# A change to a kernel

A Trainium2 kernel in raw Bass. Each change is traced through the code before it is run; then its result is given, and at the end why.

## The inputs

From the reference program:

~~~python
D_MODEL = 1024
BATCH = 1
SEQ = 256
DEPTH = 2
DEC_BATCH = 8
DEC_SEQ = 1
PAST_LEN = 2048
PAGE_SIZE = 128
N_EVEN = (DEPTH + 1) // 2
N_ODD = DEPTH // 2
SSD_HEAD_DIM = 64
SSD_HEADS = 16
D_SSD = SSD_HEADS * SSD_HEAD_DIM
SSD_GROUPS = 4
SSD_HEADS_PER_GROUP = SSD_HEADS // SSD_GROUPS
SSD_STATE = 128
SSD_CONV = 4
SSD_CHUNK = 128
SSD_CONV_DIM = D_SSD + 2 * SSD_GROUPS * SSD_STATE
DT_MIN = 0.001
DT_MAX = 0.1
GMLP_CHUNK = 128
GMLP_GROUPS = 8
D_GMLP = D_MODEL
GMLP_GROUP_DIM = D_GMLP // GMLP_GROUPS
IN_DIM = D_SSD + SSD_CONV_DIM + SSD_HEADS + 2 * D_GMLP
MIX_DIM = D_SSD + D_GMLP
D_CONF = D_MODEL
CONF_KERNEL = 31
D_FF = 2816
N_EXPERTS = 8
TOP_K = 2
RMS_EPS = 1e-6
LN_EPS = 1e-5
kernel_name = "hybrid_ssd_gmlp_conformer_moe_step"
~~~

The reference program's inputs, by name, type and shape:

~~~text
x_prompt: float32 [1, 256, 1024]
x_sample: float32 [8, 1, 1024]
state_ssm: float32 [1, 8, 16, 64, 128]
state_ssd_conv: float32 [1, 8, 3, 2048]
state_conf_conv: float32 [1, 8, 30, 1024]
norm_mix_even: float32 [1, 1024]
w_in_even: float32 [1, 1024, 5136]
ssd_conv_w: float32 [1, 4, 2048]
ssd_conv_b: float32 [1, 2048]
ssd_dt_bias: float32 [1, 16]
ssd_a_log: float32 [1, 16]
ssd_d: float32 [1, 16]
ssd_norm: float32 [1, 1024]
gmlp_ln_g: float32 [1, 1024]
gmlp_ln_b: float32 [1, 1024]
gmlp_w_s: float32 [1, 8, 128, 128]
gmlp_b_s: float32 [1, 8, 128]
w_out_even: float32 [1, 2048, 1024]
norm_ffn_even: float32 [1, 1024]
ffn_w_gate: float32 [1, 1024, 2816]
ffn_w_up: float32 [1, 1024, 2816]
ffn_w_down: float32 [1, 2816, 1024]
norm_mix_odd: float32 [1, 1024]
conf_w1: float32 [1, 1024, 2048]
conf_b1: float32 [1, 2048]
conf_dw_w: float32 [1, 31, 1024]
conf_dw_b: float32 [1, 1024]
conf_ln_g: float32 [1, 1024]
conf_ln_b: float32 [1, 1024]
conf_w2: float32 [1, 1024, 1024]
conf_b2: float32 [1, 1024]
norm_ffn_odd: float32 [1, 1024]
moe_router: float32 [1, 1024, 8]
moe_w_gate: float32 [1, 8, 1024, 2816]
moe_w_up: float32 [1, 8, 1024, 2816]
moe_w_down: float32 [1, 8, 2816, 1024]
final_norm: float32 [1024]
~~~

## The kernel

This version passes the check below. Parts that the changes do not touch are left out, as marked.

~~~python
from contextlib import ExitStack
import concourse.bass as bass
from concourse import mybir
F32 = mybir.dt.float32
I32 = mybir.dt.int32
ALU = mybir.AluOpType
ACT = mybir.ActivationFunctionType
AX = mybir.AxisListType
P = 128
D = 1024
DC = D // P
TP = 256
TS = 8
T = TP + TS
BLK = 3
ROWS = (P, P, TS)
XBC = 16
HEADS = 16
HD = 64
GR = 4
NST = 128
FF = 2816
FC = FF // P
EXP = 8
FIRST_EXPERT = 0
SEQ_RANK = (0, 2, 4, 3, 5, 1, 6, 7)
SEQ_CAP = (64, 96, 64, 96, 64, 128, 64, 64)
STATIC = 7
XROUNDS = 4
PIECES = 24
RING_PIECES = 12
RING_COLS = 33792
UPS = DC
DOWNS = 2 * DC
SEGS = ((0, 3), (3, 6), (6, 9), (9, 11))
WIDE = [P * (b1 - b0) for b0, b1 in SEGS]
HALF = 11 * P
CUT = 510
GATE_BANKS = {64: (0, 1, 2, 3), 96: (6, 7, 0, 1, 2, 3), P: (0, 1, 2, 6, 7, 3)}
UP_BANKS = {64: (6, 7, 0, 1), 96: (6, 7, 0, 1, 2, 3), P: (0, 1, 2, 6, 7, 3)}
FULLS = {cap: len(banks) - 1 for cap, banks in GATE_BANKS.items()}
HTK = (0, 2, 4, 1, 3, 5)
def exits(cap):
    if cap == 64:
        return [(k, 0, P, 0, P * b0, b1 - b0, 0, P, 0) for k, (b0, b1) in enumerate(SEGS)]
    if cap == 96:
        out = [(0, 0, P, 1, 0, 3, 0, P, 0), (1, 0, 64, 1, WIDE[0], 3, 0, P, 0), (1, 64, P, 1, WIDE[0], 2, 0, P, 0)]
        return out + [(2 + k, 0, P, 0, P * b0, b1 - b0, 0, P, 0) for k, (b0, b1) in enumerate(SEGS)]
    out = []
    for r in range(2):
        for b0, b1 in SEGS:
            nb, q0 = b1 - b0, 0
            while q0 < P:
                j, at = divmod(P * b0 + nb * q0, CUT)
                q1 = min(P, q0 + (CUT - at) // nb)
                out.append((3 * r + j, 0, P, r, P * b0, nb, q0, q1, at))
                q0 = q1
    return out
EXITS = {cap: exits(cap) for cap in (64, 96, P)}
def turns(cap):
    if cap == 64:
        return [(UP_BANKS[64][k], k + 1, 0) for k in range(4)]
    if cap == 96:
        return [(6, 1, 0), (7, 3, 0)] + [(k, 4 + k, 0) for k in range(4)]
    return [(0, 2, 0), (1, 4, 0), (2, 6, 0), (6, 8, 0), (7, 10, 0), (3, 12, 0), (0, 6, 1), (1, 12, 2)]
TURNS = {cap: turns(cap) for cap in (64, 96, P)}
TURNS_FIRST = {64: 2, 96: 3, P: 6}
TURNS_OF_DOWN = {64: (1, 2, 3, 4), 96: (3, 4, 5, 6), P: (5, 5, 6, 8)}
def piece_table():
    cols = [2816] * DOWNS + [D * (b1 - b0) for b0, b1 in SEGS for _ in range(2)]
    at, starts = 0, []
    for n in range(PIECES):
        at = 0 if n == RING_PIECES else at
        starts.append(at)
        at += cols[n]
        assert at <= RING_COLS
    before = [range(RING_PIECES, PIECES) if n < RING_PIECES else range(RING_PIECES) for n in range(PIECES)]
    last = [max(m for m in before[n] if starts[m] < starts[n] + cols[n] and starts[n] < starts[m] + cols[m])
            for n in range(PIECES)]
    slots = list(range(RING_PIECES))
    for n in range(RING_PIECES, PIECES):
        slots.append(min(m for m in range(RING_PIECES) if last[m] >= n and m not in slots[RING_PIECES:]))
        assert slots[n] <= last[n]
    return cols, starts, last, slots
COLS, STARTS, LAST_OVER, PIECE_SLOT = piece_table()
EARLY = (7, 0, 1, 6, 8, 2, 3, 4, 5, 9, 10, 11)
EARLY_WAIT = {7: ("cg", 7), 1: ("taps", 4), 6: ("taps", 6), 8: ("taps", 7), 2: ("w2", 3), 4: ("w2", 7), 10: ("ht", 5)}
SLOT_SEMS = ("w_slot0", "mw1", "w_slot1", "w_small0", "w_slot2", "w_small1", "mw6", "w_slot3", "mw8", "w_small2", "mw10",
             "mw11")
KC = 31
PE_CHUNKS = (4, 5, 6, 7)
DVE_CHUNKS = (0, 1, 2, 3)
TAPS_BETWEEN = 15
MEANS_AFTER = ((), (0, 4), (1, 5), (6, 7, 2, 3))
TG = 8
CB = 32
REPL = TP + 4 * (TG - 1)
ITEMS = 1 + EXP * XROUNDS
LOADS = FF // 256
RMS_EPS = 1e-6
LN_EPS = 1e-5
NEG_BIG = -1e30
PARAMS = (("norm_mix_even", 8), ("ssd_conv_b", 16), ("ssd_norm", 8), ("gmlp_ln_g", 8), ("gmlp_ln_b", 8),
          ("norm_ffn_even", 8), ("norm_mix_odd", 8), ("conf_b1", 16), ("conf_dw_b", 8), ("conf_ln_g", 8),
          ("conf_ln_b", 8), ("conf_b2", 8), ("norm_ffn_odd", 8))
COL = {}
for _name, _n in PARAMS:
    COL[_name] = sum(n for _, n in PARAMS[:len(COL)])
PROWS = sum(n for _, n in PARAMS)
COL["ssd_conv_w"] = 128
# ... lines 111 to 113 left out
    def add(name, *drained):
        out.append((name, drained))
# ... lines 116 to 190 left out
    at = [1, 1]
    out = []
    for s in range(EXP + 1):
        cap = SEQ_CAP[min(s, EXP - 1)]
        def use(*banks):
            got = tuple(at[b - 4] if b in banks else None for b in (4, 5))
            for b in banks:
                at[b - 4] += 1
            return got
# ... lines 200 to 208 left out
USES = bank_uses()
STEP4 = USES[EXP]["start"][0] - USES[EXP - 1]["start"][0]
STEP5 = USES[EXP]["start"][1] - USES[EXP - 1]["start"][1]
ROW_BASE = [1 + sum(SEQ_CAP[:s]) for s in range(STATIC)]
YROWS = 1 + sum(SEQ_CAP[:STATIC])
PUTS = {64: 2, 96: 4, P: 1}
PUT_BASE = [16 * sum(PUTS[SEQ_CAP[k]] for k in range(s)) for s in range(EXP)]
LO_BASE = [sum(3 if SEQ_CAP[k] == 96 else 1 for k in range(s)) for s in range(EXP)]
EXIT_BASE = [sum(len(EXITS[SEQ_CAP[k]]) for k in range(s)) for s in range(EXP)]
TURN_BASE = [sum(len(TURNS[SEQ_CAP[k]]) for k in range(s)) for s in range(EXP)]
FULL_BASE = [sum(FULLS[SEQ_CAP[k]] for k in range(s)) for s in range(EXP)]
XEXITS, XTURNS, XFULLS = len(EXITS[SEQ_CAP[STATIC]]), len(TURNS[SEQ_CAP[STATIC]]), FULLS[SEQ_CAP[STATIC]]
def build(nc, i, o):
    TILES = psum_tiles()
    NUM = {name: n for n, (name, _) in enumerate(TILES)}
    RING = 7
    ctx = ExitStack()
    with ctx:
        def sb(name, cols, dt=F32, parts=P):
            return ctx.enter_context(nc.sbuf_tensor(name, [parts, cols], dt))
        sems = {}
        def sem(name):
            if name not in sems:
                sems[name] = ctx.enter_context(nc.semaphore(name))
            return sems[name]
        for _, drained in TILES:
# ... lines 235 to 246 left out
        XT = XTt[:, :].rearrange("p (c t) -> p c t", c=DC)
        H = Ht[:, :].rearrange("p (c t) -> p c t", c=DC)
# ... lines 249 to 258 left out
        def reg(at, n):
            return region[:, at:at + n]
# ... lines 261 to 267 left out
        GV = reg(8496, DC * T).rearrange("p (c t) -> p c t", c=DC)
# ... lines 269 to 286 left out
        Z = mix[:, 0:DC, :]
        U = mix[:, DC:XBC, :]
# ... lines 289 to 294 left out
        def scr(at, n):
            return ring[:, 12288 + at:12288 + at + n]
# ... lines 297 to 313 left out
        bcd = nc.dram_tensor("sample_rows", [TS, 1024], F32).ap()
        BCS = [BCr[:, :, 0:512], BCr[:, :, 512:1024], scr(0, 1024).rearrange("p (s n) -> p s n", s=2),
               big[:, 24576:25600].rearrange("p (s n) -> p s n", s=2)]
        BC_OF = (0, 1, 3, 2, 0, 1, 0, 3)
        BC_FREE = {4: 1, 5: 2, 6: 5, 7: 3}
        BC_ALL = [16 * BC_OF.count(n) for n in range(4)]
        BC_COUNT = [16 * (BC_OF[:k].count(BC_OF[k]) + 1) for k in range(TS)]
        HT = reg(0, FC * T).rearrange("p (f t) -> p f t", f=FC)
        NPE = len(PE_CHUNKS)
# ... lines 323 to 333 left out
        CC = reg(CA0 + 8240, DC * T).rearrange("p (c t) -> p c t", c=DC)
# ... lines 335 to 340 left out
        spread = [nc.dram_tensor(f"spread{n}", [P, REPL + 3], F32).ap() for n in range(NPE)]
        htok = reg(0, 3072).rearrange("p (k d) -> p k d", k=BLK)
# ... lines 343 to 356 left out
        L = rt[:, 0:24]
# ... lines 358 to 373 left out
        NT = EXP + EXP * XROUNDS + 2
# ... lines 375 to 391 left out
        LAST_BANK = ((1, 3), (0, 2), (7, 5))
# ... lines 393 to 400 left out
        xrow = reg(18112, D)
        tint = sb("tint", 10, I32, parts=1)
        rowidx = sb("rowidx", 1 + 2 * BLK, I32)
        hrows = nc.dram_tensor("hrows", [T, D], F32).ap()
        yrows = nc.dram_tensor("yrows", [YROWS, D], F32).ap()
        psum = [ctx.enter_context(nc.psum_tensor(f"ps{b}", [P, 512], F32)) for b in range(8)]
        STAT = psum[7]
        def tile(name):
            return psum[NUM[name] % RING]
        def filled(eng, name):
            eng.wait_ge(sem("psum_full"), NUM[name] + 1)
# ... lines 412 to 416 left out
        NSM = len(small_steps)
        NBIG = len(big_steps)
        LAST_TILE = [("xbc", 4 * k + 3) for k in range(4)] + [(x, 4 * k + 3) for x in "vuz" for k in range(2)]
# ... lines 420 to 423 left out
        DMAS = {"in": 1, "out": 1, "ffn": 2, "down": 1, "conf1": 2, "conf2": 1}
        STEP = {}
# ... lines 426 to 431 left out
        REP_SEMS = [(f"w_small{n}", arrived[f"w_small{n}"]) for n in range(3)] + [(f"copied{n}", BC_ALL[n]) for n in (2, 3)]
        for n in range(3):
            arrived[f"w_small{n}"] += 64
        PIECE_SEMS = [(name, arrived.get(name, 0)) for name in SLOT_SEMS]
        def piece_cols(at):
            return both[:, STARTS[at]:STARTS[at] + COLS[at]]
        for s in range(4):
# ... lines 439 to 441 left out
        def wview(step):
            n, slot, _, _ = STEP[step]
            return ring[:, 4096 * slot:4096 * (slot + 1)] if n < NSM else ring[:, 6144 * slot:6144 * (slot + 1)]
# ... lines 445 to 447 left out
        def act_view(p0, p1, r, a0, nb, q0, q1):
            return act_sb[p0:p1, r, a0:a0 + P * nb].rearrange("p (b q) -> p b q", q=P)[:, :, q0:q1]
        def exit_view(bank, p0, p1, nb, q0, q1, at):
            return psum[bank][p0:p1, at:at + nb * (q1 - q0)].rearrange("p (q b) -> p b q", b=nb)
        block = ctx.enter_context(nc.Block())
        @block.sync
        def _(sp):
# ... lines 455 to 478 left out
            for s in small_steps + big_steps:
# ... lines 480 to 508 left out
                for to, of in pieces:
                    sp.dma_start(to, of).then_inc(sem(name), 16)
                if n == 0:
                    sp.dma_start(wdt[:, 0:DC * 16].rearrange("p (c n) -> p c n", c=DC),
# ... lines 513 to 527 left out
                for d in range(4):
                    w = REPL - (d == 3)
                    sp.dma_start(rep[n][CB * d:CB * (d + 1), :, 0:w],
                                 spread[n][:, d:d + w].rearrange("(j q) t -> q j t", j=4)).then_inc(
                        sem(REP_SEMS[n][0]), 16)
            def weights_of(e):
                return tuple(i[f"moe_w_{name}"][0, e] for name in ("gate", "up", "down"))
            def load_piece(of, at):
                if at < DOWNS:
                    c = at % DC
                    dst = piece_cols(at)
                    src = of[at // DC][:, P * c:P * (c + 1), :].rearrange("a p n -> p (a n)")
                else:
                    (b0, b1), r = SEGS[(at - DOWNS) // 2], at % 2
                    dst = piece_cols(at).rearrange("p (b n) -> p b n", b=b1 - b0)
                    first = HALF * r + P * b0
                    src = of[2][:, first:first + P * (b1 - b0), :].rearrange("a (p b) n -> p (a b) n", p=P)
                sp.dma_start(dst, src).then_inc(sem(PIECE_SEMS[PIECE_SLOT[at]][0]), 32)
            def first_expert():
                of = weights_of(slice(FIRST_EXPERT, FIRST_EXPERT + 1))
                for at in EARLY:
                    if at in EARLY_WAIT:
                        filled(sp, EARLY_WAIT[at])
                    if at == 9:
                        sp.wait_ge(sem("res_ready"), 24)
                    if at == RING_PIECES - 1:
                        sp.wait_ge(sem("t_full4"), 1)
                        sp.wait_ge(sem("t_full5"), 1)
                        sp.wait_ge(sem("hrows_stored"), 64)
                    load_piece(of, at)
                for at in range(RING_PIECES, PIECES):
                    sp.wait_ge(sem("w_used"), LAST_OVER[at] + 1)
                    load_piece(of, at)
            def expert(e, seq):
                of = weights_of(bass.ds(e, 1))
                for at in range(PIECES):
                    if at >= RING_PIECES:
                        sp.wait_ge(sem("w_used"), seq * PIECES + (LAST_OVER[at] + 1))
                    else:
                        sp.wait_ge(sem("w_used"), seq * PIECES + (LAST_OVER[at] + 1 - PIECES))
                    load_piece(of, at)
            first_expert()
            sp.wait_ge(sem("ord_ready"), 1)
            def chosen(s):
                return sp.value_load(tint[0:1, s], min_val=0, max_val=EXP - 1)
            with sp.Fori(1, EXP) as s:
                expert(chosen(bass.ds(s + 2, 1)), s)
# ... lines 575 to 588 left out
        def _(pool):
            g = nc.gpsimd
            order = [0]
            def then(ins):
                order[0] += 1
                ins.then_inc(sem("pool_step"), 1)
                pool.wait_ge(sem("pool_step"), order[0])
# ... lines 596 to 623 left out
            def load_state(b):
                pool.dma_start(st[:, b % 4], sdram[:, b]).then_inc(sem(f"st_loaded{b % 4}"), 16)
# ... lines 626 to 632 left out
            def decay(b):
                pool.wait_ge(sem(f"st_loaded{b % 4}"), 16 * (b // 4 + 1))
                s = st[:, b % 4]
                g.tensor_tensor(s, s, bc(drv[:, :, 8 + b], 2, [P, DC, NST]), ALU.mult).then_inc(sem("st_decayed"), 1)
# ... lines 637 to 668 left out
            for c in range(DC):
                last = g.tensor_tensor(ctmp[:, 240 * c:240 * (c + 1)].rearrange("p (b k) -> p b k", b=TS), ccbv[:, c],
                                       bc(wt[:, c, :], 1, [P, TS, 30]), ALU.mult)
            last.then_inc(sem("conv_side"), 1)
            pool.wait_ge(sem("h_ready"), 4 * DC)
            pool.wait_ge(sem("conv_prep"), 2)
# ... lines 675 to 681 left out
            def fetch_rows(s, t):
                cap = SEQ_CAP[min(s + 1, EXP - 1)]
                pool.wait_ge(sem("rows_known"), t + (s + 1))
                if s:
                    pool.wait_ge(sem("t_full5"), t * STEP5 + (USES[s - 1]["gather"][1] + 1))
                pool.sem_inc(sem("fetch_turn"), 1)
                pool.indirect_dma_start(
                    out=xrow[0:cap, :], out_offset=None, in_=hrows[:, :],
                    in_offset=bass.IndirectOffsetOnAxis(ap=rowidx[0:cap, 0:1], axis=0)).then_inc(sem("rows_loaded"), 16)
            def fetch_results(m, k):
                n, at = ROWS[k], 1 + BLK * m + k
                if m:
                    pool.wait_ge(sem("y_added"), k + 1)
                pool.indirect_dma_start(
                    out=yback[k][0:n, :], out_offset=None, in_=yrows[:, :],
                    in_offset=bass.IndirectOffsetOnAxis(ap=rowidx[0:n, at:at + 1], axis=0)).then_inc(sem("y_back"), 16)
# ... lines 698 to 717 left out
        def _(act):
# ... lines 719 to 723 left out
            def square(k, c, SQ):
                if k == 0:
                    act.wait_ge(sem("xT_ready"), 6)
                else:
                    act.wait_ge(sem("res_ready"), 8 * (k - 1) + c + 1)
                a.activation(SQ[:, c, :], (accT if k == 3 else XT)[:, c, :], ACT.Square).then_inc(sem("sq_ready"), 1)
            def load_root_table():
                a.activation(eps[:, 2:3], eps[:, 0:1], ACT.Sqrt)
            def root(name, e):
                act.wait_ge(sem("stat_full"), STATS.index(name) + 1)
                a.activation(rstd[:, :], STAT[:, 0:T], ACT.Sqrt, scale=1.0 / D, bias=eps[:, e:e + 1]).then_inc(
                    sem("stat_read"), 1)
# ... lines 736 to 777 left out
            def sample_bc(k):
                if k == 0:
                    act.wait_ge(sem("bcd_stored"), 16)
                if k >= 4:
                    act.wait_ge(sem("sy_mul"), BC_FREE[k])
                act.dma_start(BCS[BC_OF[k]], bcd[k:k + 1, :].rearrange("a (s n) -> a s n", s=2).broadcast_to(
                    [P, 2, 512])).then_inc(sem(f"copied{BC_OF[k]}"), 16)
# ... lines 785 to 880 left out
            def replicate(n):
                c = PE_CHUNKS[n]
                act.wait_ge(sem("ca_ready"), c + 1)
                if n >= 2:
                    act.wait_ge(sem(REP_SEMS[n - 2][0]), REP_SEMS[n - 2][1] + 64)
                act.dma_start(spread[n], ca[:, c, 0:REPL + 3]).then_inc(sem(f"copied{n % 2}"), 16)
# ... lines 887 to 936 left out
            for k in range(BLK):
                act.dma_start(hrows[P * k:P * k + ROWS[k], :], htok[0:ROWS[k], k, :]).then_inc(sem("hrows_stored"), 16)
            act.dma_start(yrows[0:1, :], htok[64:65, 2, :]).then_inc(sem("hrows_stored"), 16)
            def moe_xg(cap, n4):
                act.wait_ge(sem("t_full4"), n4 + 1)
                a.activation(xg[:, 0:4, 0:cap], psum[4][:, 0:4 * cap].rearrange("p (c j) -> p c j", c=4),
                             ACT.Copy).then_inc(sem("t_free4"), 1)
            def moe_item(s, t):
                cap = SEQ_CAP[s]
                used = PIECES * s + t * PIECES
                def silu(bank, p0, p1, r, a0, nb, q0, q1, at):
                    if bank == FULLS[cap]:
                        act.wait_ge(sem("w_used"), used + UPS)
                    else:
                        act.wait_ge(sem("gate_full"), t * XFULLS + (FULL_BASE[s] + bank + 1))
                    a.activation(act_view(p0, p1, r, a0, nb, q0, q1), exit_view(GATE_BANKS[cap][bank], p0, p1, nb, q0, q1, at),
                                 ACT.Silu).then_inc(sem("moe_silu"), 1)
# ... lines 954 to 980 left out
                for n in range(TURNS_FIRST[cap], len(TURNS[cap])):
                    columns(n)
                act.wait_ge(sem("w_used"), used + PIECES)
                n = 64 if cap == 64 else P
                if s:
# ... lines 986 to 991 left out
                if s < STATIC:
# ... lines 993 to 995 left out
                    if cap == P:
                        act.dma_start(yrows[first:first + P, :], ysb[:, :]).then_inc(sem("y_put"), 16)
                    else:
                        for h in range(2):
# ... lines 1000 to 1025 left out
        def _(dve):
            v = nc.vector
            order = [0]
            def then(ins):
                order[0] += 1
                ins.then_inc(sem("dve_step"), 1)
                dve.wait_ge(sem("dve_step"), order[0])
            def after(ins):
                order[0] += 1
                ins.then_inc(sem("dve_step"), 1)
            def reach():
                dve.wait_ge(sem("dve_step"), order[0])
            def col(name, c):
                return par[:, COL[name] + c:COL[name] + c + 1]
            def norm(k, gain):
                dve.wait_ge(sem("stat_read"), STATS.index(f"norm{k}") + 1)
                then(v.reciprocal(rstd[:, :], rstd[:, :]))
                for c in range(DC):
                    v.scalar_tensor_tensor(out=H[:, c, :], in0=XT[:, c, :], scalar=col(gain, c), in1=rstd[:, :],
                                           op0=ALU.mult, op1=ALU.mult).then_inc(sem("h_ready"), 1)
# ... lines 1046 to 1050 left out
            for k in range(6):
                n = ROWS[k // 2]
                filled(dve, ("xT", k))
                src = tile(("xT", k))[:, :].rearrange("p (c t) -> p c t", c=4)[:, :, 0:n]
                v.tensor_copy(XT[:, 4 * (k % 2):4 * (k % 2) + 4, P * (k // 2):P * (k // 2) + n], src).then_inc(
                    sem("xT_ready"), 1)
            filled(dve, "par")
# ... lines 1058 to 1063 left out
            filled(dve, "cols")
            v.tensor_copy(dfe, tile("cols")[:, 0:24]).then_inc(sem("cols_ready"), 1)
            dve.wait_ge(sem("const_ready"), 1)
            then(v.tensor_reduce(mask32, ident[:, :].rearrange("p (d m) -> p m d", d=4), AX.X, ALU.add))
# ... lines 1068 to 1105 left out
            v.scalar_tensor_tensor(out=adt.rearrange("p (k h) -> p k h", k=BLK),
                                   in0=dta.rearrange("p (k h) -> p k h", k=BLK), scalar=-1.0,
                                   in1=bc(arep, 1, [P, BLK, HEADS]), op0=ALU.mult, op1=ALU.mult).then_inc(
                sem("adt_ready"), 1)
            def layer_norm_mean(name, src, dst_sem):
                dve.wait_ge(sem("stat_full"), STATS.index(name) + 1)
                v.tensor_scalar(muS[:, :], STAT[:, 0:T], 1.0 / D, None, ALU.mult).then_inc(sem("stat_read"), 1)
                dve.wait_ge(sem("stat_read"), STATS.index(name) + 1)
                for c in range(DC):
                    v.tensor_tensor(src[:, c, :], src[:, c, :], muS[:, :], ALU.subtract).then_inc(sem(dst_sem), 1)
            def layer_norm_rstd(name):
                dve.wait_ge(sem("stat_read"), STATS.index(name) + 1)
                then(v.reciprocal(rstd[:, :], rstd[:, :]))
# ... lines 1119 to 1130 left out
            def sample_in(k):
                dve.wait_ge(sem(f"copied{BC_OF[k]}"), BC_COUNT[k])
                v.tensor_tensor(
                    t2.rearrange("p (g r n) -> p g r n", g=GR, r=2),
                    bc(BCS[BC_OF[k]][:, 0].rearrange("p (g n) -> p g n", g=GR), 2, [P, GR, 2, NST]),
                    bc(sxd[:, :, k].rearrange("p (g r) -> p g r", r=2), 3, [P, GR, 2, NST]),
                    ALU.mult).then_inc(sem("t2_ready"), 1)
                dve.wait_ge(sem("t2_ready"), k + 1)
                dve.wait_ge(sem("st_decayed"), k + 1)
                now = st[:, k % 4]
                v.tensor_tensor(now, now, t2.rearrange("p (c n) -> p c n", c=DC), ALU.add).then_inc(sem("st_new"), 1)
            def sample_out(k):
                dve.wait_ge(sem("st_new"), k + 1)
                v.tensor_tensor(
                    t3.rearrange("p (g r n) -> p g r n", g=GR, r=2),
                    bc(BCS[BC_OF[k]][:, 1].rearrange("p (g n) -> p g n", g=GR), 2, [P, GR, 2, NST]),
                    st[:, k % 4].rearrange("p (g r) n -> p g r n", r=2), ALU.mult).then_inc(sem("sy_mul"), 1)
                dve.wait_ge(sem("sy_mul"), k + 1)
                then(v.tensor_reduce(sy[:, :, k], t3.rearrange("p (c n) -> p c n", c=DC), AX.X, ALU.add))
# ... lines 1150 to 1275 left out
            def inverse_root(k):
                dve.wait_ge(sem("stat_read"), STATS.index(f"norm{k}") + 1)
                then(v.reciprocal(rstd[:, :], rstd[:, :]))
            residual(0, "wo", gain="norm_ffn_even")
            inverse_root(1)
            def gated_up(f):
                filled(dve, ("fu", f))
                v.tensor_tensor(HT[:, f, :], tile(("fu", f))[:, 0:T], rstd[:, :], ALU.mult).then_inc(
                    sem("fu_scaled"), 1)
                dve.wait_ge(sem("fu_scaled"), f + 1)
                dve.wait_ge(sem("fg_ready"), f + 1)
                v.tensor_tensor(HT[:, f, :], HT[:, f, :], siluG[:, f % 2, :], ALU.mult).then_inc(sem("fh_ready"), 1)
# ... lines 1288 to 1309 left out
            def tap(chain):
# ... lines 1311 to 1315 left out
                else:
                    dve.wait_ge(sem("dve_step"), last)
                    ins = v.scalar_tensor_tensor(out=dst, in0=ca[:, c, k:k + TP], scalar=col("conf_dw_w", 8 * k + c),
                                                 in1=dst, op0=ALU.mult, op1=ALU.add)
# ... lines 1320 to 1324 left out
            def taps(limit):
                while limit and (chains or waiting):
                    while waiting and len(chains) < 2:
                        chains.append((waiting.pop(0), 0, 0))
                    chain = tap(chains.pop(0))
                    if chain[1] < KC:
                        chains.append(chain)
                    limit -= 1
            for c in range(DC):
# ... lines 1334 to 1354 left out
                if c in DVE_CHUNKS:
                    waiting.append(c)
                if c < DC - 1:
                    taps(TAPS_BETWEEN)
            taps(KC * len(DVE_CHUNKS))
            dve.wait_ge(sem("cc_samples"), DC)
            dve.wait_ge(sem("cc_conv"), len(DVE_CHUNKS))
            dve.wait_ge(sem("cc_taps"), len(PE_CHUNKS))
            layer_norm_mean("lnc_mean", CC, "cc_cent")
            dve.wait_ge(sem("cc_cent"), DC)
            layer_norm_rstd("lnc_var")
            for c in range(DC):
                v.tensor_tensor(CC[:, c, :], CC[:, c, :], rstd[:, :], ALU.mult).then_inc(sem("cc_norm"), 1)
            v.memset(htok[:, 2, :], 0.0).then_inc(sem("moe_zero"), 1)
            after(v.memset(rtok, 0.0))
            v.memset(L, 0.0).then_inc(sem("moe_zero"), 1)
# ... lines 1371 to 1407 left out
            def select(cap, at):
                for b in range(BLK):
                    ins = v.tensor_scalar(Sel[:, b, 0:cap], iota[:, 0:cap], at(b), None, ALU.is_equal)
                ins.then_inc(sem("sel_ready"), 1)
# ... lines 1412 to 1428 left out
            def moe_xg(cap, n5):
                dve.wait_ge(sem("t_full5"), n5 + 1)
                v.tensor_copy(xg[:, 4:8, 0:cap], psum[5][:, 0:4 * cap].rearrange("p (c j) -> p c j", c=4)).then_inc(
                    sem("t_free5"), 1)
# ... lines 1433 to 1469 left out
            def rows_known(s, t):
                cap = SEQ_CAP[min(s + 1, EXP - 1)]
                if s:
                    dve.wait_ge(sem("rows_loaded"), t * 16 + 16 * s)
                v.tensor_copy(rowidx[0:cap, 0:1], psum[4][0:cap, BLK * P:BLK * P + 1]).then_inc(sem("rows_known"), 1)
            def gates_turned(n4):
                dve.wait_ge(sem("t_full4"), n4 + 1)
                v.tensor_copy(SelGT[:, :], psum[4][:, 0:BLK * P]).then_inc(sem("t_free4"), 1)
# ... lines 1478 to 1509 left out
            def moe_item(s, t):
                cap = SEQ_CAP[s]
                used = PIECES * s + t * PIECES
                def multiply(n, bank, p0, p1, r, a0, nb, q0, q1, at):
                    if bank == FULLS[cap]:
                        dve.wait_ge(sem("w_used"), used + DOWNS)
                    else:
                        dve.wait_ge(sem("up_full"), t * XFULLS + (FULL_BASE[s] + bank + 1))
                    dve.wait_ge(sem("moe_silu"), t * XEXITS + (EXIT_BASE[s] + n + 1))
                    to = act_view(p0, p1, r, a0, nb, q0, q1)
                    v.tensor_tensor(to, to, exit_view(UP_BANKS[cap][bank], p0, p1, nb, q0, q1, at), ALU.mult).then_inc(
                        sem("moe_mul"), 1)
# ... lines 1522 to 1543 left out
                moe_xg(SEQ_CAP[min(s + 1, EXP - 1)], t * STEP5 + USES[s]["gather"][1])
                dve.wait_ge(sem("w_used"), used + PIECES)
                if s:
                    dve.wait_ge(sem("y_put"), PUT_BASE[s])
# ... lines 1548 to 1557 left out
                if s == STATIC:
                    dve.wait_ge(sem("banks_read"), t * 6 + 6)
                    for k in range(BLK):
                        n = ROWS[k]
                        for h in range(2):
                            dve.wait_ge(sem("psum_full"), t * 6 + (len(TILES) + 2 * k + h + 1))
                            to = sums[k][h][0:n, :]
                            v.tensor_tensor(to, to, psum[LAST_BANK[k][h]][0:n, :], ALU.add).then_inc(
                                sem("banks_read"), 1)
            def slot_of(at):
                return lambda b: ptab[:, b, at]
# ... lines 1569 to 1597 left out
        def _(pe):
            mm, tr = nc.tensor.matmul, nc.tensor.transpose
            turn = [0]
            def claim(name):
                n = turn[0]
                assert TILES[n][0] == name, (TILES[n][0], name)
                turn[0] += 1
                if n >= RING:
                    for s, value in TILES[n - RING][1]:
                        pe.wait_ge(sem(s), value)
                return psum[n % RING]
            def done(ins):
                ins.then_inc(sem("psum_full"), 1)
            def weights(step):
                _, _, name, value = STEP[step]
                pe.wait_ge(sem(name), value)
                return wview(step)
            def project(name, w, cols, nk, src, fresh=None):
                ps = claim(name)
                for c in range(nk):
                    if fresh:
                        pe.wait_ge(sem(fresh[0]), fresh[1] + c + 1)
                    ins = mm(ps[:, 0:T], w[:, c, cols:cols + P], src[:, c, :], start=c == 0, stop=c == nk - 1)
                done(ins)
            def stat(name, ready, first, SQ, c, n=DC):
                k = STATS.index(name)
                if c == 0 and k:
                    pe.wait_ge(sem("stat_read"), k)
                pe.wait_ge(sem(ready), first + c + 1)
                ins = mm(STAT[:, 0:T], ones[:, :], SQ[:, c, :], start=c == 0, stop=c == n - 1)
                if c == n - 1:
                    ins.then_inc(sem("stat_full"), 1)
            def stat_part(name, ready, SQ):
                pe.wait_ge(sem("stat_read"), STATS.index(name))
                for c in range(DC):
                    g = 32 * (c % 4)
                    pe.wait_ge(sem(ready), c + 1)
                    ins = mm(STAT[g:g + 32, 0:T], ones[:, 0:32], SQ[:, c, :], start=c < 4, stop=c >= 4)
                ins.then_inc(sem("stat_full"), 1)
            def stat_joined(name, part):
                pe.wait_ge(sem("stat_read"), STATS.index(name))
                mm(STAT[:, 0:T], ones[:, :], part, start=True, stop=True).then_inc(sem("stat_full"), 1)
            def keep_busy(n, src):
                for _ in range(n):
                    mm(STAT[:, 0:T], ident[:, :], src, start=True, stop=True)
            def stat_two(k):
                pe.wait_ge(sem("stat_read"), STATS.index(f"norm{k}"))
                pe.wait_ge(sem("sq_summed"), k)
                mm(STAT[:, 0:T], ones[:, :], SQ2[:, 0, :], start=True, stop=False)
                pe.wait_ge(sem("sq_ready"), 8 * k + DC)
                mm(STAT[:, 0:T], ones[:, :], SQ2[:, DC - 1, :], start=False, stop=True).then_inc(sem("stat_full"), 1)
            pe.wait_ge(sem("const_ready"), 1)
            for k in range(6):
# ... lines 1651 to 1657 left out
                done(ins)
            pe.wait_ge(sem("par_loaded"), 16 * (len(PARAMS) + 3))
            ps = claim("par")
            for k in range(4):
# ... lines 1662 to 1824 left out
            AHEAD = 3
# ... lines 1826 to 1893 left out
            MEAN_ORDER = sum(MEANS_AFTER, ())
# ... lines 1895 to 1941 left out
            for s in range(2):
                w = weights(("conf2", s))[:, 0:4096].rearrange("p (c n) -> p c n", c=DC)
                for j in range(4):
                    project(("w2", 4 * s + j), w, P * j, DC, CC, ("cc_ready", 0) if s + j == 0 else None)
                    for c in range(3) if 4 * s + j == 3 else range(4 * s + j - 1, 4 * s + j) if 4 * s + j > 3 else ():
                        logits(c)
            def turn_rows(name, m, k, src):
                ps = claim((name, m))
                n = ROWS[k // 2]
                for j in range(4):
                    c = 4 * (k % 2) + j
                    ins = tr(ps[0:n, P * j:P * (j + 1)], src[:, c, P * (k // 2):P * (k // 2) + n], ident[:, :])
                done(ins)
# ... lines 1955 to 1959 left out
            for m in range(1, 3):
                turn_rows("ht", m, HTK[m], H)
            pe.wait_ge(sem("stat_read"), len(STATS))
            ps = claim("rtok")
            for k in range(BLK):
# ... lines 1965 to 1972 left out
            for k in range(BLK):
                mm(ps[:, 8 * k:8 * k + 8], supper[:, :], mask[:, 8 * k:8 * k + 8], start=True, stop=k == 0)
                for b in range(k):
                    mm(ps[:, 8 * k:8 * k + 8], ones[:, :], mask[:, 8 * b:8 * b + 8], start=False, stop=b == k - 1)
            for b in range(BLK):
                ins = mm(ps[:, 24:32], ones[:, :], mask[:, 8 * b:8 * b + 8], start=b == 0, stop=b == BLK - 1)
            done(ins)
            assert turn[0] == len(TILES)
            keep_busy(3, accT[:, 0, :])
            def gather(cap, value, n4, n5, halves=(0, 1)):
                pe.wait_ge(sem("sel_ready"), value)
                for half in halves:
                    n = (n4, n5)[half]
                    if not isinstance(n, int) or n:
                        pe.wait_ge(sem(f"t_free{4 + half}"), n)
                    for c in range(4):
                        d = 4 * half + c
                        for b in range(BLK):
                            ins = mm(psum[4 + half][:, cap * c:cap * (c + 1)], htok[:, b, P * d:P * (d + 1)],
                                     Sel[:, b, 0:cap], start=b == 0, stop=b == BLK - 1)
                    ins.then_inc(sem(f"t_full{4 + half}"), 1)
            def turn_rows_in(cap, value, n4, n5, looped):
                pe.wait_ge(sem("rows_loaded"), value)
                for half, n in enumerate((n4, n5)):
                    pe.wait_ge(sem(f"t_free{4 + half}"), n)
                    for c in range(4):
                        d = 4 * half + c
                        out, rows = psum[4 + half][:, cap * c:cap * (c + 1)], xrow[0:cap, P * d:P * (d + 1)]
                        if looped:
                            ins = mm(out, rows, ident[0:cap, 0:cap], start=True, stop=True)
                        else:
                            ins = tr(out, rows, ident[0:cap, 0:cap])
                    ins.then_inc(sem(f"t_full{4 + half}"), 1)
            def row_ids(cap, chosen, n4):
                pe.wait_ge(sem("t_free4"), n4)
                pe.wait_ge(sem("sel_ready"), chosen)
                for b in range(BLK):
                    ins = mm(psum[4][0:cap, BLK * P:BLK * P + 1], Sel[:, b, 0:cap], tokid[:, b:b + 1], start=b == 0,
                             stop=b == BLK - 1)
                ins.then_inc(sem("t_full4"), 1)
            def turn_gates(value, n4):
                pe.wait_ge(sem("t_free4"), n4)
                pe.wait_ge(sem("selg_ready"), value)
                for b in range(BLK):
                    ins = tr(psum[4][:, P * b:P * (b + 1)], SelG[:, b, :], ident[:, :])
                ins.then_inc(sem("t_full4"), 1)
            def turn_sums(k, n4, n5):
                n = ROWS[k]
                for h, count in enumerate((n4, n5)):
                    pe.wait_ge(sem(f"t_free{4 + h}"), count)
                    for j in range(4):
                        ins = tr(psum[4 + h][0:n, P * j:P * (j + 1)], accT[:, 4 * h + j, P * k:P * k + n], ident[:, :])
                    ins.then_inc(sem(f"t_full{4 + h}"), 1)
            def moe_item(s, t):
                cap = SEQ_CAP[s]
                def piece(n):
                    slot = PIECE_SLOT[n]
                    loads = PIECE_SLOT.count(slot)
                    name, base = PIECE_SEMS[slot]
                    pe.wait_ge(sem(name), t * (32 * loads) + (base + 32 * (loads * s + n // RING_PIECES + 1)))
                    return piece_cols(n)
                def bank_free(up, at):
                    if s and (UP_BANKS if up else GATE_BANKS)[cap][at] in (6, 7) and (cap == 64 or not up):
                        pe.wait_ge(sem("ysb_lo"), t + LO_BASE[s])
                        pe.wait_ge(sem("ysb_hi"), t + s)
                    if up and (cap != 64 or at >= 2):
                        n = {64: (0, 0, 1, 2), 96: (1, 3, 4, 5, 6, 7), P: (2, 4, 6, 8, 10, 12)}[cap][at]
                        pe.wait_ge(sem("moe_silu"), t * XEXITS + (EXIT_BASE[s] + n))
                def chunk(up, c):
                    w = piece(UPS * up + c)
                    banks = (UP_BANKS if up else GATE_BANKS)[cap]
                    order = list(range(len(banks)))
                    if cap == 96 and not up and c < DC - 1:
                        order = order[2:] + order[:2]
                    for at in order:
                        if c == 0:
                            bank_free(up, at)
                        ps = psum[banks[at]]
                        if cap == P:
                            r, first = at // 3, CUT * (at % 3)
                            n = min(CUT, HALF - first)
                            ins = mm(ps[:, 0:n], xg[:, c, 0:P], w[:, HALF * r + first:HALF * r + first + n],
                                     start=c == 0, stop=c == DC - 1)
                        elif cap == 96 and at < 2:
                            for h in range(2):
                                k = 2 * h + at
                                for r in range(2):
                                    first = HALF * r + P * SEGS[k][0]
                                    rows = 64 * h + 32 * r
                                    ins = mm(ps[rows:rows + 32, 0:WIDE[k]], xg[:, c, 64:96],
                                             w[:, first:first + WIDE[k]], start=c == 0, stop=c == DC - 1)
                        else:
                            k = at - 2 if cap == 96 else at
                            for r in range(2):
                                first = HALF * r + P * SEGS[k][0]
                                ins = mm(ps[64 * r:64 * r + 64, 0:WIDE[k]], xg[:, c, 0:64], w[:, first:first + WIDE[k]],
                                         start=c == 0, stop=c == DC - 1)
                        if c == DC - 1 and at != order[-1]:
                            ins.then_inc(sem("up_full" if up else "gate_full"), 1)
                    ins.then_inc(sem("w_used"), 1)
                def turn_act(n):
                    bank, muls, behind = TURNS[cap][n]
                    pe.wait_ge(sem("moe_mul"), t * XEXITS + (EXIT_BASE[s] + muls))
                    if behind:
                        pe.wait_ge(sem("ht_ready"), t * XTURNS + (TURN_BASE[s] + behind))
                    if cap == P:
                        k, r = (n % 3, n // 3) if n < 6 else (3, n - 6)
                        b0, b1 = SEGS[k]
                    elif cap == 96 and n < 2:
                        b0, b1, r = 3 * n, 3 * n + 3, 1
                    else:
                        (b0, b1), r = SEGS[n - 2 if cap == 96 else n], 0
                    for b in range(b0, b1):
                        rows = 64 if cap == 96 and r and b == 5 else P
                        ins = tr(psum[bank][:, P * (b - b0):P * (b - b0) + rows], act_sb[0:rows, r, P * b:P * (b + 1)],
                                 ident[0:rows, 0:rows])
                    ins.then_inc(sem("t_act"), 1)
                def down(k):
                    b0, b1 = SEGS[k]
                    pe.wait_ge(sem("ht_ready"), t * XTURNS + (TURN_BASE[s] + TURNS_OF_DOWN[cap][k]))
                    ws = []
                    for r in range(2):
# ... lines 2095 to 2104 left out
                        if cap != 96:
                            ins.then_inc(sem("w_used"), 1)
                    if cap == 96:
                        for b in range(b0, b1):
                            for h in range(2):
                                for r in range(2):
                                    at = 64 * h + 32 * r
                                    ins = mm(psum[7][at:at + 32, :], hT32[:, k % 2, b - b0, k // 2, r, :],
                                             ws[r][:, b - b0, 512 * h:512 * (h + 1)], start=b == 0, stop=b == 10)
                        ins.then_inc(sem("w_used"), 2)
                pe.wait_ge(sem("t_free4"), t * STEP4 + ((USES[s - 1]["gather"][0] if s else 0) + 1))
                pe.wait_ge(sem("t_free5"), t * STEP5 + ((USES[s - 1]["gather"][1] if s else 0) + 1))
# ... lines 2117 to 2151 left out
            def drained(banks):
                for n in range(len(TILES) - RING, len(TILES)):
                    if n % RING in banks:
                        for s, value in TILES[n][1]:
                            pe.wait_ge(sem(s), value)
# ... lines 2157 to 2168 left out
STATS = ("norm0", "lnv_mean_part", "lnv_mean", "lnv_var_part", "lnv_var", "norm1", "norm2", "lnc_mean", "lnc_var", "norm3")
_INS = ['x_prompt', 'x_sample', 'state_ssm', 'state_ssd_conv', 'state_conf_conv', 'norm_mix_even', 'w_in_even',
# ... lines 2171 to 2174 left out
_OUTS = [("y_prompt", (1, TP, D)), ("y_sample", (TS, 1, D)), ("ssm_prompt", (1, 1, HEADS, HD, NST)),
# ... lines 2176 to 2178 left out
def kernel(**inputs):
# ... lines 2180 to 2184 left out
    arrays, ins, outs = {}, {}, {}
    for name in _INS:
        a = _np.ascontiguousarray(inputs[name])
        arrays[f"in_{name}_dram"] = a
        ins[name] = nc.dram_tensor(f"in_{name}_dram", a.shape, _mybir.dt.from_np(a.dtype), kind="ExternalInput").ap()
    for name, shape in _OUTS:
        outs[name] = nc.dram_tensor(f"out_{name}_dram", shape, _mybir.dt.float32, kind="ExternalOutput").ap()
# ... lines 2192 to 2195 left out
~~~

## The check

Each version is built for the chip and then run in the instruction-level simulator with its race detector on. The run must end, and the outputs must be finite and agree with the reference within bounds. A version can fail by a data race, a semaphore race, a deadlock, NaN or inf, wrong values, a read of memory that it has not written, or a refusal by the build. The simulator fills memory that was never written with NaN and refuses most reads of bytes that still belong to an earlier tile.

## Change 1, to the kernel above

~~~diff
--- before.py
+++ after.py
@@ -27,11 +27,12 @@
 SEQ_CAP = (64, 96, 64, 96, 64, 128, 64, 64)
 STATIC = 7
 XROUNDS = 4
-PIECES = 24
-RING_PIECES = 12
+PIECES = 16
+RING_PIECES = 6
 RING_COLS = 33792
-UPS = DC
-DOWNS = 2 * DC
+PAIRS = DC // 2
+UPS = PAIRS
+DOWNS = 2 * PAIRS
 SEGS = ((0, 3), (3, 6), (6, 9), (9, 11))
 WIDE = [P * (b1 - b0) for b0, b1 in SEGS]
 HALF = 11 * P
@@ -67,7 +68,7 @@
 TURNS_FIRST = {64: 2, 96: 3, P: 6}
 TURNS_OF_DOWN = {64: (1, 2, 3, 4), 96: (3, 4, 5, 6), P: (5, 5, 6, 8)}
 def piece_table():
-    cols = [2816] * DOWNS + [D * (b1 - b0) for b0, b1 in SEGS for _ in range(2)]
+    cols = [2 * 2816] * DOWNS + [D * (b1 - b0) for b0, b1 in SEGS for _ in range(2)]
     at, starts = 0, []
     for n in range(PIECES):
         at = 0 if n == RING_PIECES else at
@@ -79,14 +80,14 @@
             for n in range(PIECES)]
     slots = list(range(RING_PIECES))
     for n in range(RING_PIECES, PIECES):
-        slots.append(min(m for m in range(RING_PIECES) if last[m] >= n and m not in slots[RING_PIECES:]))
-        assert slots[n] <= last[n]
+        shared = [m for m in range(RING_PIECES) if m <= last[n] and last[m] >= n and m not in slots[RING_PIECES:]]
+        slots.append(min(shared) if shared else max(slots) + 1)
     return cols, starts, last, slots
 COLS, STARTS, LAST_OVER, PIECE_SLOT = piece_table()
 EARLY = (7, 0, 1, 6, 8, 2, 3, 4, 5, 9, 10, 11)
 EARLY_WAIT = {7: ("cg", 7), 1: ("taps", 4), 6: ("taps", 6), 8: ("taps", 7), 2: ("w2", 3), 4: ("w2", 7), 10: ("ht", 5)}
-SLOT_SEMS = ("w_slot0", "mw1", "w_slot1", "w_small0", "w_slot2", "w_small1", "mw6", "w_slot3", "mw8", "w_small2", "mw10",
-             "mw11")
+SLOT_SEMS = ("mw1", "mw6", "mw8", "mw10", "mw11", "w_small2", "w_slot0", "w_slot1", "w_slot2", "w_slot3")
+assert max(PIECE_SLOT) < len(SLOT_SEMS)
 KC = 31
 PE_CHUNKS = (4, 5, 6, 7)
 DVE_CHUNKS = (0, 1, 2, 3)
@@ -534,15 +535,20 @@
                 return tuple(i[f"moe_w_{name}"][0, e] for name in ("gate", "up", "down"))
             def load_piece(of, at):
                 if at < DOWNS:
-                    c = at % DC
+                    first = 2 * P * (at % PAIRS)
                     dst = piece_cols(at)
-                    src = of[at // DC][:, P * c:P * (c + 1), :].rearrange("a p n -> p (a n)")
+                    src = of[at // PAIRS][:, first:first + 2 * P, :].rearrange("a (p i) n -> p (a i n)", i=2)
                 else:
                     (b0, b1), r = SEGS[(at - DOWNS) // 2], at % 2
                     dst = piece_cols(at).rearrange("p (b n) -> p b n", b=b1 - b0)
                     first = HALF * r + P * b0
                     src = of[2][:, first:first + P * (b1 - b0), :].rearrange("a (p b) n -> p (a b) n", p=P)
                 sp.dma_start(dst, src).then_inc(sem(PIECE_SEMS[PIECE_SLOT[at]][0]), 32)
+            def load_half(of, at, half):
+                first = 2 * P * (at % PAIRS)
+                dst = piece_cols(at)[:, 2816 * half:2816 * (half + 1)]
+                src = of[at // PAIRS][:, first:first + 2 * P, :].rearrange("a (p i) n -> p i (a n)", i=2)[:, half]
+                sp.dma_start(dst, src).then_inc(sem(PIECE_SEMS[PIECE_SLOT[at]][0]), 16)
             def first_expert():
                 of = weights_of(slice(FIRST_EXPERT, FIRST_EXPERT + 1))
                 for at in EARLY:
@@ -550,11 +556,11 @@
                         filled(sp, EARLY_WAIT[at])
                     if at == 9:
                         sp.wait_ge(sem("res_ready"), 24)
-                    if at == RING_PIECES - 1:
+                    if at == 2 * RING_PIECES - 1:
                         sp.wait_ge(sem("t_full4"), 1)
                         sp.wait_ge(sem("t_full5"), 1)
                         sp.wait_ge(sem("hrows_stored"), 64)
-                    load_piece(of, at)
+                    load_half(of, at // 2, at % 2)
                 for at in range(RING_PIECES, PIECES):
                     sp.wait_ge(sem("w_used"), LAST_OVER[at] + 1)
                     load_piece(of, at)
@@ -1979,6 +1985,8 @@
             done(ins)
             assert turn[0] == len(TILES)
             keep_busy(3, accT[:, 0, :])
+            def in_pairs(rows, d):
+                return rows.rearrange("t (a p i) -> t a i p", p=P, i=2)[:, d // 2, d % 2]
             def gather(cap, value, n4, n5, halves=(0, 1)):
                 pe.wait_ge(sem("sel_ready"), value)
                 for half in halves:
@@ -1988,7 +1996,7 @@
                     for c in range(4):
                         d = 4 * half + c
                         for b in range(BLK):
-                            ins = mm(psum[4 + half][:, cap * c:cap * (c + 1)], htok[:, b, P * d:P * (d + 1)],
+                            ins = mm(psum[4 + half][:, cap * c:cap * (c + 1)], in_pairs(htok[:, b, :], d),
                                      Sel[:, b, 0:cap], start=b == 0, stop=b == BLK - 1)
                     ins.then_inc(sem(f"t_full{4 + half}"), 1)
             def turn_rows_in(cap, value, n4, n5, looped):
@@ -1997,7 +2005,7 @@
                     pe.wait_ge(sem(f"t_free{4 + half}"), n)
                     for c in range(4):
                         d = 4 * half + c
-                        out, rows = psum[4 + half][:, cap * c:cap * (c + 1)], xrow[0:cap, P * d:P * (d + 1)]
+                        out, rows = psum[4 + half][:, cap * c:cap * (c + 1)], in_pairs(xrow[0:cap, :], d)
                         if looped:
                             ins = mm(out, rows, ident[0:cap, 0:cap], start=True, stop=True)
                         else:
@@ -2039,7 +2047,8 @@
                         n = {64: (0, 0, 1, 2), 96: (1, 3, 4, 5, 6, 7), P: (2, 4, 6, 8, 10, 12)}[cap][at]
                         pe.wait_ge(sem("moe_silu"), t * XEXITS + (EXIT_BASE[s] + n))
                 def chunk(up, c):
-                    w = piece(UPS * up + c)
+                    at = UPS * up + c // 2
+                    w = (piece_cols(at) if c % 2 else piece(at))[:, 2816 * (c % 2):2816 * (c % 2 + 1)]
                     banks = (UP_BANKS if up else GATE_BANKS)[cap]
                     order = list(range(len(banks)))
                     if cap == 96 and not up and c < DC - 1:
@@ -2069,7 +2078,8 @@
                                          start=c == 0, stop=c == DC - 1)
                         if c == DC - 1 and at != order[-1]:
                             ins.then_inc(sem("up_full" if up else "gate_full"), 1)
-                    ins.then_inc(sem("w_used"), 1)
+                    if c % 2:
+                        ins.then_inc(sem("w_used"), 1)
                 def turn_act(n):
                     bank, muls, behind = TURNS[cap][n]
                     pe.wait_ge(sem("moe_mul"), t * XEXITS + (EXIT_BASE[s] + muls))
~~~

### Trace

1. The diff, hunk by hunk.
 - Constants: `PIECES` 24 to 16, `RING_PIECES` 12 to 6, `PAIRS` = 4, `UPS` = 4, `DOWNS` = 8.
 - `piece_table`: gate/up pieces are 5632 columns; the slot rule may now add slots beyond the ring.
 - `SLOT_SEMS`: ten names reordered, `w_small0` and `w_small1` dropped, an assert added.
 - `load_piece`: row pairs per partition; new `load_half`, 2816 columns, increment 16.
 - `first_expert`: twelve halves, gate at `2 * RING_PIECES - 1`.
 - New `in_pairs`, used in `gather` on `htok` and in `turn_rows_in` on `xrow`.
 - `chunk`: halves of a pair piece; `w_used` increments only on odd `c`.

2. Ring layout. Pieces 0 to 5 start at 0, 5632, 11264, 16896, 22528, 28160 and end at 33792, exactly `RING_COLS`. Pieces 6 and 7 cover 0–5632 and 5632–11264. Down pieces 8 to 13 are 3072 wide and start at 11264, 14336, 17408, 20480, 23552, 26624; pieces 14 and 15 are 2048 wide, at 29696 and 31744, ending at 33792. The assert `at <= RING_COLS` holds and no memory is added.

3. `last`. For 0 to 5 it is 6, 7, 9, 11, 13, 15. For 6 to 15 it is 0, 1, 2, 3, 3, 4, 4, 5, 5, 5. Example: piece 9 covers 14336–17408, overlapping pieces 2 and 3, so 3. Every overlap is in the other half of the ring, so the maxima are well defined.

4. Slots by hand. 6 takes 0 and 7 takes 1. 8 takes 2 (`last[2]` = 9). 9 takes 3, since 2 is used. 10 allows m ≤ 3 only, and of those 3 is used while the rest fail, so it gets `max(slots) + 1` = 6. 11 takes 4. 12 finds nothing and gets 7. 13 takes 5. 14 gets 8 and 15 gets 9. Maximum 9 is below the ten names, so the new assert passes. Slots 0 to 5 have two loads per expert; slots 6 to 9 have one.

5. Are the early loads still placed as the chunk reads them? `load_half(of, 7 // 2, 1)` writes piece 3 at 16896 + 2816 = 19712, equal to 7 · 2816, the previous start of chunk 7. So every `EARLY_WAIT` still guards the same columns. The last entry, 11, meets the `2 * RING_PIECES - 1` gate. Both halves of a piece add 16 to one semaphore, 32 together; a wait for the full 32 needs both transfers complete. The Trainium skill's page on DMA says only the full count means that the data landed, and here both counts are demanded. This closes.

6. Does the channel permutation agree? The load `"a (p i) n -> p (a i n)"` puts row 256a + 2p + i on partition p, half i. `load_half` picks `[:, half]` of the same view. `in_pairs` takes column 256(d // 2) + 2p + d % 2. `chunk` uses piece `c // 2`, half `c % 2`, against `xg[:, c]`. For d = c = 5: rows 512 + 2p + 1 on both sides. The contraction pairs match. The new stationary operand has one free dim, step 2, count 128, and its partitions still come from dim 0, so it is an ordinary access pattern. It reads bytes in the same rows that the earlier operand set read, already ordered by `htok_ready` and `rows_loaded`.

7. `w_used` count. Gate adds 4, up adds 4, downs add 8 (one per piece, or 2 per segment at cap 96): 16 per item, equal to `PIECES`. The even `c` of a pair sends no increment; the odd one does, after both halves were read in order. `used + UPS` = 4 marks the end of gate and `used + DOWNS` = 8 the end of up. These close for the printed waits.

8. Do waits on the slot semaphores match the new load counts? The wait is unchanged: `pe.wait_ge(sem(name), t * (32 * loads) + (base + 32 * (loads * s + n // RING_PIECES + 1)))`. The term `n // RING_PIECES` was the ordinal of the load in its slot when every slot had two loads and n ran to 23 over 12. Now it runs over 6. For s = 0, t = 0:
 - n = 0: slot 0, base + 32; the two halves give 32. Met.
 - n = 6: slot 0, 6 // 6 = 1, base + 64; halves plus `load_piece` give 64. Met.
 - n = 8 and 9: slots 2 and 3, base + 64. Met.
 - n = 10: slot 6 (`w_slot0`), `loads` = 1, 10 // 6 = 1, base + 64. Only piece 10 uses this slot, adding 32 per expert. Not met by expert 0's load.
 - n = 12: slot 7, 12 // 6 = 2, base + 96 against 32.
 - n = 13: slot 5, `loads` = 2, base + 96 against 64.

9. Can the missing 32 for n = 10 arrive later? The next load of piece 10 is expert 1's, behind `sp.wait_ge(sem("w_used"), seq * PIECES + (LAST_OVER[at] + 1))` = 16 + 4 = 20. While PE stands at piece 10 of item 0, `w_used` is 8 from the chunks plus 2 from pieces 8 and 9, so 10. SP is in fact held sooner: expert 1's piece 3 needs 16 + 12 − 16 = 12. Neither side moves.

10. Could `base` be smaller than the real prior count? It is `arrived.get(name, 0)`, taken after earlier loads are tallied; `w_slot0` and `w_slot1` were already used in this way as bases in the passing version, where a too-small base would let piece 0 start before its load. For `w_slot1` the shortfall is 64, and for slot 5 it is 32, so several names would have to be off. Lines of `down` are partly left out: the fetch of `ws[r]` is not printed. The printed `ws[r][:, b - b0, ...]` needs a down piece, and `piece` is the only printed wait for its arrival.

11. Other hazards before that point: `in_pairs` and the halves come first and closed; the reused `w_small2` has its base taken after the `+= 64`, and its first ring load, half 10, follows the `("ht", 5)` wait. Nothing earlier was found to fail.

12. Weighing: the layout, pairing and `w_used` counts hold, but single-load slots are waited on as if loaded twice or three times. The forecast is that PE stops in the first item's second down segment, with SP held on `w_used`: a deadlock on every schedule. The remaining doubt is the unprinted fetch line in `down`.

Verdict before the run: it deadlocks (chance of passing: 4 in 100).

### Result

The version deadlocked.

~~~text
DeadlockException: Deadlock detected!
simulate(): machine quiescent with 54 timeline(s) still parked — deadlock:
  core 0 I-1273: parked on SemWait { wait: SyncWait { sync_type: semaphore, id: 232, ant_name: Some("t_act"), wait_mode: sem_ge_imm, wait_value: Some(4), wait_reg: None }, receive_overhead_ns: 8 }
  core 0 I-2943: parked on SemWait { wait: SyncWait { sync_type: semaphore, id: 172, ant_name: Some("w_used"), wait_mode: sem_ge_imm, wait_value: Some(16), wait_reg: None }, receive_overhead_ns: 7 }
[cut]
~~~

## Trying a fix

Step 8 found it: `n // RING_PIECES` is no load ordinal. Its stop at piece 10 leaves `w_used` at 10, below the printed wait for 16; the `t_act` wait for 4 likely follows. The cut message names no slot semaphore. The wait needs the ordinal within `PIECE_SLOT`.

~~~diff
--- before.py
+++ after.py
@@ -2038,5 +2038,5 @@
                     loads = PIECE_SLOT.count(slot)
                     name, base = PIECE_SEMS[slot]
-                    pe.wait_ge(sem(name), t * (32 * loads) + (base + 32 * (loads * s + n // RING_PIECES + 1)))
+                    pe.wait_ge(sem(name), t * (32 * loads) + (base + 32 * (loads * s + PIECE_SLOT[:n].count(slot) + 1)))
                     return piece_cols(n)
                 def bank_free(up, at):
~~~

Pieces 10, 12, 14 and 15 now wait for `base + 32` in item 0, and 11 and 13 for `base + 64`, exactly what their loads supply. Each later item adds `32 * loads`. A second load of a slot follows the first one's use, so no count is ambiguous. The risk left is a use of the old piece numbers in left-out lines, or a base on a reused semaphore; both look unlikely. Chance of passing: 88 in 100.

The patched version passed the check.

The pass confirms that arrival waits counted by `PIECE_SLOT` let all items end with right values. The left-out lines that the forecast named as a risk held no fault that the check finds. The patch cures the fault, adds no order beyond the arrivals and gives up nothing of the change; no other printed line uses the quotient. The patched version was not run on a chip.

## Why change 1 failed

The rule comes from the code: a wait can end only if the increments that do not themselves depend on it reach its value. Before the change every slot had two loads, and `n // RING_PIECES` over 12 was 0 or 1, the load's true ordinal. A chip would hang too (not run): the Trainium skill's page on debugging hangs lists unsatisfiable semaphore waits among the usual causes.

The trace in hindsight. The forecast was right. Steps 8 and 9 decided it, and their numbers recount correctly. Step 10 has one slip: "a too-small base would let piece 0 start before its load", said of `w_slot0` and `w_slot1`; in the passing version `w_slot1` was slot 2, so there it concerned piece 2. Nothing rests on it. Steps 10 and 12 leaned on the unprinted fetch in `down`. The patched version alters only the wait in `piece` and passes, which settles that the down pieces wait through it, and that the bases, the paired loads and `in_pairs` pass in the simulator.

To carry over. When a change lets ring slots carry different numbers of loads, recompute each arrival wait by counting the loads already sent to that slot, and look for quotients such as `n // RING_PIECES` that assumed every slot was loaded equally often.
